# A change to a kernel

A Trainium2 kernel in Tile. Each change is traced through the code before it is run; then its result is given, and at the end why.

## The inputs

From the reference program:

~~~python
D_MODEL = 1024
BATCH = 1
SEQ = 512
DEPTH = 2
GRID_W = 64
CTX_LEN = 256
CHUNK = 64
GLA_HEADS = 4
GLA_DK = 64
GLA_DV = 128
GLA_GATE_RANK = 16
GLA_GATE_TAU = 16.0
ATT_Q_HEADS = 8
ATT_KV_HEADS = 2
ATT_HEAD_DIM = 64
ATT_GROUP = ATT_Q_HEADS // ATT_KV_HEADS
ROPE_AXIS_DIM = ATT_HEAD_DIM // 2
ROPE_THETA = 10000.0
Q_BLOCK = 128
HGRN_HEADS = 8
HGRN_DF = 128
HGRN_DV = D_MODEL // HGRN_HEADS
D_FF = ((8 * D_MODEL + 3 * 256 - 1) // (3 * 256)) * 256
EVEN_SIZES = (GLA_HEADS * GLA_DK, GLA_HEADS * GLA_DK, GLA_HEADS * GLA_DV, GLA_HEADS * GLA_DV, 2 * GLA_GATE_RANK,
              ATT_Q_HEADS * ATT_HEAD_DIM, ATT_KV_HEADS * ATT_HEAD_DIM, ATT_KV_HEADS * ATT_HEAD_DIM)
ODD_SIZES = (HGRN_HEADS * HGRN_DF,) * 3 + (HGRN_HEADS * HGRN_DV,) * 2
EVEN_MIX = GLA_HEADS * GLA_DV + ATT_Q_HEADS * ATT_HEAD_DIM
ODD_MIX = HGRN_HEADS * HGRN_DV
kernel_name = 'hybrid_gla_gqa_hgrn2_prefix_dit'
_drawn_inputs = setup_inputs
def setup_inputs(seed: int = 0) -> dict:
    key = jax.random.key(seed)
    ks = iter(jax.random.split(key, 32))
    n_even, n_odd = (DEPTH + 1) // 2, DEPTH // 2
    D = D_MODEL
    def nrm(shape, scale):
        return scale * jax.random.normal(next(ks), shape, jnp.float32)
    def gain(shape):
        return 1.0 + nrm(shape, 0.02)
    return {
        'x': nrm((BATCH, SEQ, D), 1.0),
        'c': nrm((BATCH, D), 1.0),
        'ctx': nrm((BATCH, CTX_LEN, D), 1.0),
        'c_ctx': nrm((D,), 1.0),
        'mod_w': nrm((DEPTH, D, 6 * D), D ** -0.5),
        'mod_b': nrm((DEPTH, 6 * D), 0.02),
        'norm_pre_mix': gain((DEPTH, D)),
        'norm_post_mix': gain((DEPTH, D)),
        'norm_pre_ffn': gain((DEPTH, D)),
        'norm_post_ffn': gain((DEPTH, D)),
        'even_w_in': nrm((n_even, D, sum(EVEN_SIZES)), D ** -0.5),
        'gla_w_gate': nrm((n_even, 2, GLA_GATE_RANK, GLA_HEADS * GLA_DK), GLA_GATE_RANK ** -0.5),
        'gla_b_gate': nrm((n_even, 2, GLA_HEADS * GLA_DK), 0.02),
        'gla_out_norm': gain((n_even, GLA_DV)),
        'att_q_norm': gain((n_even, ATT_HEAD_DIM)),
        'att_k_norm': gain((n_even, ATT_HEAD_DIM)),
        'even_w_out': nrm((n_even, EVEN_MIX, D), EVEN_MIX ** -0.5),
        'odd_w_in': nrm((n_odd, D, sum(ODD_SIZES)), D ** -0.5),
        'hgrn_lower_bounds': nrm((2, DEPTH, HGRN_HEADS * HGRN_DF), 0.1),
        'hgrn_out_norm': gain((n_odd, HGRN_DV)),
        'odd_w_out': nrm((n_odd, ODD_MIX, D), ODD_MIX ** -0.5),
        'ffn_w_gate': nrm((DEPTH, D, D_FF), D ** -0.5),
        'ffn_w_up': nrm((DEPTH, D, D_FF), D ** -0.5),
        'ffn_w_down': nrm((DEPTH, D_FF, D), D_FF ** -0.5),
    }
def setup_inputs(seed=0):
    import zlib
    import numpy as np
    out = dict(_drawn_inputs(seed))
    spreads = {}
    factors = {'norm_post_mix': 3.838,
     'norm_pre_ffn': 3.491,
     'norm_post_ffn': 12.474,
     'gla_b_gate': 8.0,
     'gla_out_norm': 5.807,
     'att_q_norm': 8.0,
     'att_k_norm': 8.0,
     'hgrn_lower_bounds': 32.142,
     'hgrn_out_norm': 200.0}
    for name, (base, spread) in spreads.items():
        noise = np.random.default_rng([zlib.crc32(name.encode()), seed]).standard_normal(out[name].shape)
        drawn = base * np.exp(spread * noise) if base else spread * noise
        out[name] = jnp.asarray(drawn.astype(out[name].dtype))
    for name, factor in factors.items():
        out[name] = (out[name] * factor).astype(out[name].dtype)
    return out
~~~

## The kernel

This version passes the check below. Parts that the changes do not touch are left out, as marked.

~~~python
from contextlib import ExitStack
import concourse.bass as bass
import concourse.tile as tile
from concourse import mybir
from concourse._compat import with_exitstack
from concourse.masks import make_identity
F32 = mybir.dt.float32
F32R = mybir.dt.float32r
BF16 = mybir.dt.bfloat16
U8 = mybir.dt.uint8
AF = mybir.ActivationFunctionType
ALU = mybir.AluOpType
AX = mybir.AxisListType
PSUM = bass.MemoryType.PSUM
P = 128
D = 1024
KD = D // P
SEQ = 512
CTX = 256
NT = SEQ + CTX
NTT = NT // P
LT = SEQ // P
DFF = 2816
NFC = DFF // P
EPS = 1e-6
WU = 1024
AHEAD = 3
ORDER = "q kv qk0 v0 c0 prep l0 qk1 v1 g0 c1 r0 l1 g1"
LATE = 1
RD = (18, 20, 22)
MW = (2, 5, 8, 11, 14)
ACCP = 1
FILL0 = 4
R_C, R_CC, R_NPM, R_MB, R_NQM, R_NPF, R_NQF, R_BG, R_LB, R_GG, R_HG, R_END = 0, 8, 16, 32, 128, 144, 160, 176, 180, 212, 213, 214
class Split:
    def __init__(self, net, latpool):
        self.net, self.latpool, self.tiles = net, latpool, {}
    def at(self, i, k, tok):
        r = int(tok.start >= SEQ)
        if r not in self.tiles:
            pool, n = (self.net.hc, CTX) if r else (self.latpool, SEQ)
            self.tiles[r] = [
                pool.tile([P, KD, n], F32R, tag=f"h{x}{r}", bufs=1, name=f"h{x}{r}") for x in "HL"
            ]
        return self.tiles[r][i][:, k, tok.start - SEQ * r : tok.stop - SEQ * r]
    def hl(self, k, tok):
        return self.at(0, k, tok), self.at(1, k, tok)
class Net:
    def __init__(self, ctx, tc, I, out, dbg=None):
        self.tc, self.nc, self.I, self.out, self.dbg = tc, tc.nc, I, out, dbg or {}
        tc.nc.scalar.preload_act_table_set("silu_and_others")
        self.turn = 0
        pool = lambda name, bufs=1, **k: ctx.enter_context(tc.tile_pool(name=name, bufs=bufs, **k))
        self.cst = pool("cst")
        self.wp = pool("wp")
        self.hc = pool("hc")
        self.sm = pool("sm", 4)
        self.ps = pool("ps", space=PSUM)
        self.dr = pool("dr", space=bass.MemoryType.DRAM)
    def pool(self, name, bufs=1):
        return self.tc.tile_pool(name=name, bufs=bufs, reuse_waits="tile")
    def open_pool(self, name, side="left"):
        return self.tc.alloc_tile_pool(name=name, bufs=1, side=side, reuse_waits="tile")
    def mm_tile(self, name):
        return self.ps.tile([P, 1024], F32, tag="mm", bufs=2, name=name)
    def sc_tile(self, name, which=None):
        if which is None:
            self.turn = which = 1 - self.turn
        return self.ps.tile([P, 512], F32, tag=f"sc{which}", bufs=1, name=name)
    def tr_tile(self, name):
        return self.ps.tile([P, 512], F32, tag="tr", bufs=2, name=name)
    def dump(self, name, ap):
        if name in self.dbg:
            self.nc.sync.dma_start(out=self.dbg[name], in_=ap)
    def constants(self):
        nc, I, cst = self.nc, self.I, self.cst
        self.ident = cst.tile([P, P], F32, name="ident")
        make_identity(nc, self.ident)
        self.neghalf = cst.tile([P, 1], F32, name="neghalf")
        nc.gpsimd.memset(self.neghalf, -0.5)
        self.one = cst.tile([P, 1], F32, name="one")
        nc.gpsimd.memset(self.one, 1.0)
        self.col = cst.tile([P, R_END], F32, name="col")
# ... lines 84 to 92 left out
        self.scT = cst.tile([P, KD, 32], F32, name="scT")
# ... lines 94 to 98 left out
        )
        self.modcol, self.gates = {}, {}
    def col_rows(self, nm, r0, r1, parts):
        rows = self.wp.tile([P, WU], F32, tag="mraw", bufs=2, name=nm)[: r1 - r0, :P]
        for at, src, n in parts:
            self.nc.scalar.dma_start(out=rows[at - r0 : at - r0 + n, :], in_=src)
        pt = self.tr_tile(f"pt_{nm}")
        self.nc.tensor.transpose(pt[:, 0 : r1 - r0], rows, self.ident[0 : r1 - r0, 0 : r1 - r0])
        self.nc.vector.tensor_copy(self.col[:, r0:r1], pt[:, 0 : r1 - r0])
    def late_constants(self):
        nc, I, cst = self.nc, self.I, self.cst
# ... lines 110 to 120 left out
        self.masks = cst.tile([P, 5, 32], U8, name="masks")
        mf = self.wp.tile([P, WU], F32, tag="mraw", bufs=2, name="masks_f")[:, :160].rearrange("p (m i) -> p m i", m=5)
        nc.scalar.dma_start(out=mf, in_=I["const_masks"])
        nc.vector.tensor_copy(self.masks, mf)
    def lower_bounds(self):
        nc, cst = self.nc, self.cst
        a0 = self.col[:, R_LB : R_LB + 32].rearrange("p (d l k) -> p d l k", d=2, l=2)
        tmp = self.wp.tile([P, WU], F32, tag="mraw", bufs=2, name="lb_tmp")
# ... lines 129 to 139 left out
        self.lb = cst.tile([P, 2, 8], F32, name="lb")
        nc.vector.tensor_tensor(s, e[:, :, 0, :], e[:, :, 1, :], op=ALU.add)
        nc.vector.tensor_tensor(self.lb, s, e[:, :, 0, :], op=ALU.subtract)
        self.lb1 = cst.tile([P, 2, 8], F32, name="lb1")
        nc.vector.tensor_scalar(self.lb1, self.lb, -1.0, 1.0, op0=ALU.mult, op1=ALU.add)
        self.nlb1 = cst.tile([P, 2, 8], F32, name="nlb1")
        nc.vector.tensor_scalar(self.nlb1, self.lb1, -1.0, None, op0=ALU.mult)
    def mod_tiles(self, l, ms):
        for m in ms:
            self.modcol[l, m] = self.cst.tile([P, 2, 8], F32, name=f"modcol{l}{m}")
    def mod_loads(self, l, ms, k, pool, bufs):
        us = []
        for m in ms:
            u = (pool or self.wp).tile([P, WU], F32, tag="mraw", bufs=bufs, name=f"mraw{l}{m}{k}")
            self.nc.sync.dma_start(out=u, in_=self.I["mod_w"][l, k * P : (k + 1) * P, m * D : (m + 1) * D])
            us.append(u)
        return us
    def mod_cols(self, l, acc, n, outs):
        nc = self.nc
        rows = self.wp.tile([P, WU], F32, tag="mraw", bufs=2, name="modrows")[:, :n]
        nc.vector.tensor_copy(rows, acc)
        pt = self.tr_tile("modT")
        nb = n // P
        for b in range(nb):
# ... lines 164 to 173 left out
    def mod_group(self, l, ms, which=None, pool=None, bufs=2):
        self.mod_tiles(l, ms)
        n = 256 * len(ms)
        per = 4 // len(ms)
        acc = self.sc_tile("mod_acc", which)[:, :n]
        for k in range(KD):
            us = self.mod_loads(l, ms, k, pool, bufs)
            for j in range(4):
                self.nc.tensor.matmul(
                    acc[32 * j : 32 * j + 32, :],
                    self.scT[:, k, :],
                    us[j // per][:, (j % per) * n : (j % per) * n + n],
                    start=(k == 0),
                    stop=(k == KD - 1),
                    tile_position=(0, 32 * j),
                )
        self.mod_cols(l, acc, n, [(m, r, 0, per * i, r, per) for i, m in enumerate(ms) for r in range(2)])
    def mod_vec(self, pool, l, jobs):
        nc = self.nc
        ms = sorted({m for m, _ in jobs})
        accs = [pool.tile([P, D], F32, tag="macc", bufs=2, name=f"macc{l}{m}{r}") for m, r in jobs]
        for k in range(KD):
            for m, u in zip(ms, self.mod_loads(l, ms, k, None, 2)):
                for a, (mm, r) in zip(accs, jobs):
                    s = self.scT[:, k, r : r + 1]
                    if mm != m:
# ... lines 200 to 216 left out
    def mod_m(self, l, m):
        return self.modcol[l, m]
    def affine(self, l, m_scale, row, streams=2):
        a = self.cst.tile([P, 2, 8], F32, name=f"aff{l}{m_scale}")
        gain = self.col[:, row + 8 * l : row + 8 * l + 8]
        self.nc.vector.scalar_tensor_tensor(
            a[:, :streams],
            self.mod_m(l, m_scale)[:, :streams],
            1.0,
            gain[:, None, :].to_broadcast([P, streams, 8]),
            op0=ALU.add,
            op1=ALU.mult,
        )
        return a
    def gate_rows(self, l, m, row, streams=2):
        nc = self.nc
        n = 8 * streams
        gc = self.sm.tile([P, 2, 8], F32, tag="gc", bufs=2, name=f"gc{l}{m}")[:, :streams]
        gain = self.col[:, row + 8 * l : row + 8 * l + 8]
        nc.vector.tensor_tensor(gc, self.mod_m(l, m)[:, :streams], gain[:, None, :].to_broadcast([P, streams, 8]), op=ALU.mult)
        pt = self.tr_tile(f"gcT{l}{m}")
        nc.tensor.transpose(pt[0:n, 0:P], gc.rearrange("p r k -> p (r k)"), self.ident)
        gt = self.wp.tile([P, WU], F32, tag="mraw", bufs=2, name=f"gt{l}{m}")[0:n, :P]
        nc.vector.tensor_copy(gt, pt[0:n, 0:P])
        self.gates[l, m] = self.dr.tile([streams, D], F32, name=f"gd{l}{m}")
        nc.scalar.dma_start(out=self.gates[l, m].rearrange("r (k p) -> (r k) p", p=P), in_=gt)
    def gate_row(self, pool, l, m, r):
        gv = pool.tile([P, D], F32, tag="gv", bufs=2, name=f"gv{l}{m}{r}")
        self.nc.scalar.dma_start(out=gv, in_=self.gates[l, m][r : r + 1, :].to_broadcast([P, D]))
        return gv
    def rstd(self, ss, n, w=1):
        nc = self.nc
        ms = self.sm.tile([P, w], F32, tag=f"ms{w}", name="ms")
        nc.vector.tensor_scalar(ms, ss, 1.0 / n, EPS, op0=ALU.mult, op1=ALU.add)
        rs = self.sm.tile([P, w], F32, tag=f"rs{w}", name="rs")
        nc.gpsimd.tensor_tensor(rs, ms, self.neghalf.to_broadcast([P, w]), op=ALU.pow)
        return rs
    def sumsq(self, pool, src):
        junk = self.wp.tile([P, D], BF16, tag="mraw", bufs=2, name="junk")
        ss = self.sm.tile([P, 1], F32, tag="ss", name="ss")
        self.nc.scalar.activation(junk, src, AF.Square, accum_out=ss)
        return ss
    def pre_norm(self, pool, t, xt, A, B, h):
# ... lines 260 to 262 left out
        xn = pool.tile([P, D], F32, tag="xn", bufs=2, name=f"xn{t}")
        nc.vector.tensor_scalar(xn, xt, rs, None, op0=ALU.mult)
        tok = slice(t * P, (t + 1) * P)
        for hf in range(2):
            pt = self.tr_tile(f"hT{t}{hf}")
            f = pool.tile([P, 4, P], F32, tag="hf", bufs=2, name=f"hf{t}{hf}")
            for kk in range(4):
# ... lines 270 to 277 left out
    def put(self, h, k, tok, f):
        H, L = h.hl(k, tok)
        self.nc.scalar.copy(H, f)
        self.nc.vector.tensor_tensor(L, f, H.bitcast(F32), op=ALU.subtract)
    def post_norm(self, pool, y, x, gv):
        nc = self.nc
        rs = self.rstd(self.sumsq(pool, y), D)
        tmp = pool.tile([P, D], F32, tag="xn", bufs=2, name="pn")
        nc.vector.scalar_tensor_tensor(tmp, y, rs, gv, op0=ALU.mult, op1=ALU.mult)
        nc.vector.tensor_tensor(x, x, tmp, op=ALU.add)
    def unit(self, src, k, n, pool=None):
        nc = self.nc
        raw = self.wp.tile([P, WU], F32, tag="raw", bufs=3, name="raw")
        H = (pool or self.wp).tile([P, WU], F32R, tag="wH", bufs=4, name="wH")
        L = (pool or self.wp).tile([P, WU], F32R, tag="wL", bufs=4, name="wL")
        m = k * n
        rv = raw[:, :m].rearrange("p (k n) -> p k n", k=k)
        nc.sync.dma_start(out=rv, in_=src)
        nc.scalar.copy(H[:, :m], raw[:, :m])
        nc.vector.tensor_tensor(L[:, :m], raw[:, :m], H[:, :m].bitcast(F32), op=ALU.subtract)
        return H[:, :m].rearrange("p (k n) -> p k n", k=k), L[:, :m].rearrange("p (k n) -> p k n", k=k)
    def unit_cols(self, w, c0, n=P):
        return self.unit(w[:, c0 : c0 + n].rearrange("(k p) m -> p k m", p=P), KD, n)
    def mm3(self, out, stat, mov, first, last):
        mm = self.nc.tensor.matmul
        mm(out, stat[0], mov[0], start=first, stop=False)
        mm(out, stat[0], mov[1], start=False, stop=False)
        mm(out, stat[1], mov[0], start=False, stop=last)
    def gemm_T(self, pt, W, h, groups, o=0):
        for t0, n in groups:
            for k in range(KD):
                self.mm3(
                    pt[:, t0 - o : t0 - o + n],
                    (W[0][:, k, :], W[1][:, k, :]),
                    h.hl(k, slice(t0, t0 + n)),
                    k == 0,
                    k == KD - 1,
                )
    def nat_units(self, w, c0, n, half):
        src = w[half * 512 : half * 512 + 512, c0 : c0 + n].rearrange("(k p) m -> p k m", p=P)
        if 4 * n <= WU:
            return [self.unit(src, 4, n)]
        return [self.unit(src[:, 2 * q : 2 * q + 2, :], 2, n) for q in range(2)]
    def gemm_nat(self, w, c0, n, h, tiles, evac, psum=None, us=None):
        us = us or self.nat_units(w, c0, n, 0) + self.nat_units(w, c0, n, 1)
        kp = KD // len(us)
        for t0 in tiles:
            pt = (psum or self.mm_tile)("nat").rearrange("p (a b) -> p a b", a=2)
            for a in range(2):
                tok = slice((t0 + a) * P, (t0 + a + 1) * P)
                for k in range(KD):
                    W = us[k // kp]
# ... lines 330 to 336 left out
            evac(t0, pt)
    def acc_part(self, units, act, tiles, ys, first, end=None):
        nc = self.nc
        n = len(units)
        for i, t in enumerate(tiles):
            if i % 2 == ACCP:
                pt = self.mm_tile("acc")
                pts = [pt[:, :512], pt[:, 512:]]
                outs = [(slice(0, D), pt)]
# ... lines 346 to 366 left out
    def rows_unit(self, w, c, pool=None):
        return self.unit(w[c * P : (c + 1) * P, :].rearrange("p (o n) -> p o n", o=1), 1, D, pool)
    def scan(self, pool, nm, arr, q, ksum, dscale, f, nt, hpp, V, Sf0, Sb0, final, o_evac):
        nc = self.nc
        N = nt * P
# ... lines 372 to 374 left out
        def rowp(hh):
            return slice(kd * hh, kd * hh + kd)
        def rowt(hh):
            return kd * hh if hpp > 1 else 0
        CT = pool.tile([P, ns, 32], F32, tag="CT", bufs=2, name=f"CT{nm}")
# ... lines 380 to 401 left out
        while b < P:
            qk = pool.tile([P, 2, N], F32, tag="qk", bufs=4, name=f"qk{nm}{b}")
            src = arr[:, 0, :]
            inap = bass.AP(
                tensor=src.tensor, offset=src.offset, ap=[src.ap[0], [N, 2], [2 * b, N // (2 * b)], [2 * N + b, 2], [1, b]]
            )
            nc.scalar.copy(qk.rearrange("p a (n h o) -> p a n h o", h=2, o=b), inap)
# ... lines 409 to 424 left out
        ST = pool.tile([P, ns, P], F32, tag="qk" if hpp > 1 else "ST", bufs=4 if hpp > 1 else 1, name=f"ST{nm}")
# ... lines 426 to 450 left out
        for d, S0, a in ((0, Sf0, 0), (1, Sb0, 2)):
# ... lines 452 to 454 left out
            kn = pool.tile([P, len(steps), P], F32, tag="kn", bufs=1 if hpp > 1 else 2, name=f"kn{nm}{d}")
            prev = S0
            if prev is not None:
                states[d][order[0]] = prev
            pt = self.tr_tile(f"knp{nm}{d}")
            for i, t in enumerate(steps):
                nc.tensor.transpose(pt[:, i * P : (i + 1) * P], arr[:, a, t * P : (t + 1) * P], self.ident)
            nc.scalar.copy(kn, pt[:, : len(steps) * P].rearrange("p (s i) -> p s i", s=len(steps)))
            pd = self.sc_tile(f"pd{nm}{d}").rearrange("p (s v) -> p s v", s=4)
            for i, t in enumerate(steps):
                for hh in range(hpp):
                    nc.tensor.matmul(
                        pd[rowp(hh), i, :], kn[:, i, rowp(hh)], V(t, hh), start=True, stop=True, tile_position=(0, rowt(hh))
                    )
            for i, t in enumerate(steps):
                S = pool.tile([P, P], F32, tag="S", bufs=10, name=f"S{nm}{d}{t}")
# ... lines 471 to 477 left out
        for hh, t0, n in groups:
            po = self.tr_tile(f"po{nm}").rearrange("p (s v) -> p s v", s=4)
            for t in range(t0, t0 + n):
                terms = [(ST[:, hh * nt + t, :], V(t, hh))]
                for d, a in ((0, 3), (1, 1)):
                    S = states[d].get(t)
# ... lines 484 to 488 left out
        return ends
    def even_mixer(self, h, mix, zu, last):
        nc, I = self.nc, self.I
        w = I["even_w_in"][0]
        natq = mix.tile([P, NTT, 512], F32, name="natq")
        natk = mix.tile([P, NTT, 256], F32, name="natk")
        gv = mix.tile([P, NTT, 512], F32, name="gvo")
        tiles = (4, 0, 2)
        groups = ((0, 512), (512, 256))
        def q_part(n):
            return natq.rearrange("p t (m n e) -> p t m n e", m=4, n=2)[:, :, :, n, :]
        mg = self.pool("mixg")
        mixg = mg.__enter__()
        gqk = [mixg.tile([P, NT], F32, tag=f"gqk{x}", bufs=1, name=f"gqk{2 * x}") for x in range(2)]
        og = [p.tile([P, NTT, 256], F32, name=f"og{c}") for c, p in enumerate((mixg, mix))]
        tp = self.open_pool("gate")
        zn = tp.tile([P, NTT, 32], F32, name="zn")
        zT = tp.tile([32, NT], F32, name="zT")
        def ev_z(t0, pt):
            nc.scalar.copy(zn[:, t0 : t0 + 2, :], pt[:, :, 0:32])
            nc.scalar.copy(q_part(0)[:, t0 : t0 + 2], pt[:, :, 32:288].rearrange("p t (m e) -> p t m e", m=4))
        with self.tc.issue_after(last):
            self.gemm_nat(w, 1536, 288, h, tiles, ev_z, us=zu)
        wg = tp.tile([32, 2, 256], F32, name="wg")
        nc.gpsimd.memset(wg, 0.0)
        for d in range(2):
            nc.scalar.dma_start(out=wg[16 * d : 16 * d + 16, d, :], in_=I["gla_w_gate"][0, d])
        for g in range(0, NTT, 4):
            pt = self.tr_tile("zTp")
            n = min(4, NTT - g)
            for i in range(n):
                nc.tensor.transpose(pt[0:32, i * P : (i + 1) * P], zn[:, g + i, :], self.ident)
# ... lines 521 to 526 left out
        def ev_q(t0, pt):
            nc.scalar.copy(q_part(1)[:, t0 : t0 + 2], pt[:, :, :256].rearrange("p t (m e) -> p t m e", m=4))
        def ev_kv(t0, pt):
            nc.scalar.copy(natk[:, t0 : t0 + 2, :], pt[:, :, :256])
        gp = self.open_pool("gla")
        gq, gk, ends = {}, {}, {}
        def qk(c):
            for x in (c, c + 2):
                pt = self.mm_tile(f"gqk{x}")
                self.gemm_T(pt, self.unit_cols(w, x * P), h, groups)
                t = gqk[x // 2] if c == 0 else mixg.tile([P, NT], F32, tag=f"gqk{x // 2}", bufs=1, name=f"gqk{x}")
                if x < 2:
                    nc.scalar.mul(t, pt[:, :NT], 0.125)
                    gq[c] = t
                else:
                    nc.scalar.copy(t, pt[:, :NT])
                    gk[c] = t
        def values(c):
            def ev_v(t0, pt):
                nc.scalar.copy(gv[:, t0 : t0 + 2, 256 * c : 256 * c + 256], pt[:, :, :256])
            self.gemm_nat(w, 512 + 256 * c, 256, h, tiles, ev_v)
        def job(c, i):
            t0, nt = ((LT, 2), (0, LT))[i]
            ends[c] = self.gla_job(gp, c, t0, nt, fs[c][i], gq[c], gk[c], gv, ends.get(c))
        def gates(c):
            def eo(t0, pt):
                nc.scalar.activation(og[c][:, t0 : t0 + 2, :], pt[:, :, :256], AF.Silu)
            self.gemm_nat(w, 1024 + 256 * c, 256, h, tiles, eo)
        def readout(c, tiles=tiles):
            for t0 in tiles:
                cs = slice(256 * c, 256 * c + 256)
                o = gv[:, t0 : t0 + 2, cs].rearrange("p t (h v) -> p t h v", h=2)
                sq = self.wp.tile([P, WU], F32, tag="mraw", bufs=2, name="sq")[:, :512]
                nc.scalar.activation(sq.rearrange("p (t n) -> p t n", t=2), gv[:, t0 : t0 + 2, cs], AF.Square)
                ss = self.sm.tile([P, 4], F32, tag="ss4", name="ss4")
                nc.vector.tensor_reduce(ss, sq.rearrange("p (x v) -> p x v", v=P), axis=AX.X, op=ALU.add)
                rs = self.rstd(ss, P, 4)
                rb = rs.rearrange("p (t h) -> p t h", t=2)[:, :, :, None].to_broadcast([P, 2, 2, P])
                nc.vector.tensor_tensor(o, o, rb, op=ALU.mult)
                nc.vector.tensor_tensor(gv[:, t0 : t0 + 2, cs], gv[:, t0 : t0 + 2, cs], og[c][:, t0 : t0 + 2, :], op=ALU.mult)
        def att_q():
            self.gemm_nat(w, 1536 + 288, 256, h, tiles, ev_q)
        def att_kv():
            self.gemm_nat(w, 1536 + 544, 256, h, tiles, ev_kv)
        for step in ORDER.split():
            {
                "qk0": lambda: qk(0), "qk1": lambda: qk(1), "v0": lambda: values(0), "v1": lambda: values(1),
                "c0": lambda: job(0, 0), "l0": lambda: job(0, 1), "c1": lambda: job(1, 0), "l1": lambda: job(1, 1),
                "q": att_q, "kv": att_kv, "prep": lambda: self.att_prep(mixg, natq, natk),
                "g0": lambda: gates(0), "g1": lambda: gates(1), "r0": lambda: readout(0),
            }[step]()
        gp.release()
        mg.__exit__(None, None, None)
        self.dump("glao", gv)
        with self.pool("att") as ap:
            cat = Split(self, h.latpool)
            def heads_done(j, o, tok):
                self.put(cat, 4 + j, tok, o)
            self.attention(ap, natq, natk, heads_done, {i: (lambda t=t: readout(1, (t,))) for i, t in zip(RD, tiles)})
            self.gated_T(ap, lambda t, hh: gv[:, t, hh * P : (hh + 1) * P], 4, R_GG, cat, ((4, 2), (0, 4)))
            self.mod_group(0, (4,), 1)
        return cat
    def gla_gates(self, mixg, tp, c, zT, wg):
        nc = self.nc
        self.tc.keep_in_program_order(nc.scalar.preload_act_table_set("natural_log_exp_and_others"))
        fs = []
        for t0, N in ((SEQ, CTX), (0, SEQ)):
            f = mixg.tile([P, 2, N], F32, tag=f"glaf{c}{t0}", bufs=1, name=f"glaf{c}{t0}")
            for d in range(2):
# ... lines 596 to 598 left out
                am = tp.tile([P, 2, SEQ], F32, tag="am", bufs=2, name="am")
# ... lines 600 to 608 left out
    def gla_job(self, gp, c, t0, nt, f, gq, gk, gv, states):
        nc = self.nc
        N = nt * P
        tok = slice(t0 * P, t0 * P + N)
        nm = f"g{c}{t0}"
        arr = gp.tile([P, 4, N], F32, tag="arr", bufs=2, name=f"arr{nm}")
# ... lines 615 to 619 left out
        def V(t, hh):
            return gv[:, t0 + t, (2 * c + hh) * P : (2 * c + hh + 1) * P]
        def evac(hh, t, n, po):
            nc.scalar.copy(gv[:, t0 + t : t0 + t + n, (2 * c + hh) * P : (2 * c + hh + 1) * P], po)
        s0 = states or (None, None)
        return self.scan(gp, nm, arr, q, k, 2.0, f, nt, 2, V, s0[0], s0[1], t0 >= LT, evac)
    def gated_T(self, pool, src, nh, grow, cat, groups):
        nc = self.nc
        gain = self.col[:, grow : grow + 1]
        for hh in range(nh):
            for t0, n in groups:
                pt = self.tr_tile("catT")
                for i in range(n):
                    nc.tensor.transpose(pt[:, i * P : (i + 1) * P], src(t0 + i, hh), self.ident)
                tok = slice(t0 * P, (t0 + n) * P)
                cf = pool.tile([P, 512], F32, tag="cf", bufs=2, name="cf")
                nc.vector.tensor_scalar(cf[:, : n * P], pt[:, : n * P], gain, None, op0=ALU.mult)
                self.put(cat, hh, tok, cf[:, : n * P])
    def att_prep(self, mixg, natq, natk):
        nc, I = self.nc, self.I
        tab = self.wp.tile([P, WU], F32, tag="mraw", bufs=2, name="rope")
        cs = tab[:, :256].rearrange("p (t c e) -> p t c e", t=LT, c=2)
        gn = tab[:, 256:384].rearrange("p (i e) -> p i e", i=2)
        nc.scalar.dma_start(out=cs, in_=I["const_rope"])
        nc.scalar.dma_start(out=gn[:, 0, :], in_=I["att_q_norm"].to_broadcast([P, 64]))
        nc.scalar.dma_start(out=gn[:, 1, :], in_=I["att_k_norm"].to_broadcast([P, 64]))
        tab2 = self.wp.tile([P, WU], F32, tag="mraw", bufs=2, name="rope2")
        rot = mixg.tile([P, 2, 2, LT, 64], F32, tag="glaf00", bufs=1, name="rot")
        gc, gs = rot[:, 0], rot[:, 1]
        for g in range(2):
            gv = gn[:, g, :].rearrange("p (e o) -> p e o", o=2)[:, None, :, :].to_broadcast([P, LT, 32, 2])
            cb, sb = (cs[:, :, i, :][:, :, :, None].to_broadcast([P, LT, 32, 2]) for i in range(2))
            gcv, gsv = (x[:, g].rearrange("p t (e o) -> p t e o", o=2) for x in (gc, gs))
# ... lines 653 to 655 left out
        for i, t in enumerate((4, 5, 0, 1, 2, 3)):
            u = (tab[:, 384:], tab2[:, :640])[i % 2].rearrange("p (h e) -> p h e", e=64)
            parts = [
                (i, x.rearrange("p (h e) -> p h e", e=64), slice(lo, lo + n), n)
                for i, x, lo, n in ((0, natq[:, t, :], 0, 8), (1, natk[:, t, 0:128], 8, 2))
            ]
            ss = self.sm.tile([P, 10], F32, tag="ss10", name="ss10")
# ... lines 663 to 666 left out
            for g, x, hs, n in parts:
                nc.vector.tensor_tensor(x, x, rs[:, hs][:, :, None].to_broadcast([P, n, 64]), op=ALU.mult)
                if t >= LT:
                    nc.vector.tensor_tensor(x, x, gn[:, g, :][:, None, :].to_broadcast([P, n, 64]), op=ALU.mult)
                    continue
                xv = x.rearrange("p h (e o) -> p h e o", o=2)
                uv = u[:, hs, :].rearrange("p h (e o) -> p h e o", o=2)
                sb = gs[:, g, t, :].rearrange("p (e o) -> p e o", o=2)[:, None, :, :].to_broadcast([P, n, 32, 2])
                nc.vector.tensor_tensor(uv, xv[:, :, :, ::-1], sb, op=ALU.mult)
                nc.vector.tensor_tensor(x, x, gc[:, g, t, :][:, None, :].to_broadcast([P, n, 64]), op=ALU.mult)
                nc.vector.tensor_tensor(x, x, u[:, hs, :], op=ALU.add)
    def attention(self, ap, natq, natk, done, between):
        nc, I = self.nc, self.I
        kv, qs = {}, {}
        for r, n in ((1, CTX), (0, SEQ)):
            kv[r] = [ap.tile([P, 2, n], F32R, tag=f"k{x}{r}", name=f"k{x}{r}") for x in "HL"]
            qs[r] = ap.tile([P, 8, n], F32R, tag=f"qs{r}", name=f"qs{r}")
        half = (slice(0, 64), slice(64, P))
        def keys(g, gn):
            kH, kL = kv[int(g >= LT)]
            pk = self.tr_tile("kT")[:, : gn * P]
            for i in range(gn):
                nc.tensor.transpose(pk[:, i * P : (i + 1) * P], natk[:, g + i, 0:128], self.ident)
            for n in range(2):
                for to in (n, 1 - n):
                    nc.scalar.mul(kH[half[to], n, :], pk[half[n]], -0.125)
                    nc.vector.scalar_tensor_tensor(
                        kL[half[to], n, :], pk[half[n]], -0.125, kH[half[n], n, :].bitcast(F32), op0=ALU.mult, op1=ALU.subtract
                    )
        def q_of(t):
            r = int(t >= LT)
            return qs[r], slice((t - r * LT) * P, (t - r * LT + 1) * P)
        def queries(t):
            q, tok = q_of(t)
            pt = self.tr_tile("qT")
            for m in range(4):
                nc.tensor.transpose(pt[:, m * P : (m + 1) * P], natq[:, t, m * P : (m + 1) * P], self.ident)
            pv = pt.rearrange("p (m i) -> p m i", m=4)
            for n in range(2):
                H = q[half[n], 4 * n : 4 * n + 4, tok]
                nc.scalar.copy(H, pv[half[n]])
                nc.vector.tensor_tensor(q[half[1 - n], 4 * n : 4 * n + 4, tok], pv[half[n]], H.bitcast(F32), op=ALU.subtract)
        keys(LT, NTT - LT)
        for t in range(LT, NTT):
            queries(t)
        meanwhile = {MW[0]: lambda: keys(0, LT)}
        meanwhile.update({MW[1 + t]: (lambda t=t: queries(t)) for t in range(LT)})
        def probs(hd, t):
            n = hd // 4
            q, tok = q_of(t)
            s = self.mm_tile("S")
            kn = 0
            for r in (0, 1) if t < LT else (1,):
                m = (SEQ, CTX)[r]
                for i, k in enumerate(kv[r]):
                    nc.tensor.matmul(s[:, kn : kn + m], q[:, hd, tok], k[:, n, :], start=(i == 0), stop=(i == 1))
                kn += m
            mx = self.sm.tile([P, 1], F32, tag="amx", name="amx")
            nc.vector.tensor_reduce(mx, s[:, :kn], axis=AX.X, op=ALU.min)
            p = ap.tile([P, NT], F32, tag="prob", bufs=4, name="prob")
            sm = self.sm.tile([P, 1], F32, tag="asm", name="asm")
            nc.scalar.activation(p[:, :kn], s[:, :kn], AF.Exp, bias=mx, scale=-1.0, accum_out=sm)
            r = self.sm.tile([P, 1], F32, tag="ars", name="ars")
            nc.vector.reciprocal(r, sm)
            nc.vector.tensor_scalar(p[:, :kn], p[:, :kn], r, None, op0=ALU.mult)
            return p, kn
        def turned(p, kn):
            pT = ap.tile([P, NTT, P], F32, tag="probT", bufs=4, name="probT")
            nch = kn // P
            for g in range(0, nch, 4):
                pn = min(4, nch - g)
                pt = self.tr_tile("pT")
                for i in range(pn):
                    nc.tensor.transpose(pt[:, i * P : (i + 1) * P], p[:, (g + i) * P : (g + i + 1) * P], self.ident)
                dst = pT[:, g : g + pn, :]
                src = pt[:, : pn * P].rearrange("p (c i) -> p c i", c=pn)
                if g == 0:
                    nc.scalar.copy(dst, src)
                else:
                    nc.vector.tensor_copy(dst, src)
            return pT
        pos = {}
        def values(j, t, pTs):
            t0, n = (0, LT) if t < LT else (LT, NTT - LT)
            kt = range(NTT) if t < LT else range(LT, NTT)
            if t == t0:
                pos[j] = self.sc_tile("attO", 0)
            po = pos[j]
            cs = slice((t - t0) * P, (t - t0 + 1) * P)
            for ci, c in enumerate(kt):
                for a in range(2):
                    vs = 128 + 64 * (j // 2)
                    nc.tensor.matmul(
                        po[64 * a : 64 * a + 64, cs],
                        natk[:, c, vs : vs + 64],
                        pTs[a][:, ci, :],
                        start=(ci == 0),
                        stop=(ci == len(kt) - 1),
                        tile_position=(0, 64 * a),
                    )
            if t == t0 + n - 1:
                tok = slice(t0 * P, (t0 + n) * P)
                done(j, po[:, : n * P], tok)
        items = [(j, t, a) for ts in (range(LT, NTT), range(LT)) for j in range(4) for t in ts for a in range(2)]
        ps, pTs, late = {}, {}, []
        for i in range(len(items) + AHEAD):
            for x in (meanwhile, between):
                if i in x:
                    x[i]()
            if i < len(items):
                j, t, a = items[i]
                ps[i] = probs(2 * j + a, t)
            if i >= AHEAD:
                j, t, a = items[i - AHEAD]
                pTs[a] = turned(*ps.pop(i - AHEAD))
                if a:
                    late.append((j, t, pTs))
                    pTs = {}
            while len(late) > (LATE if i < len(items) + AHEAD - 1 else 0):
                values(*late.pop(0))
    def odd_mixer(self, h, mix):
        nc, I = self.nc, self.I
        w = I["odd_w_in"][0]
        fi = mix.tile([P, NTT, D], F32, name="fio")
        for c0 in range(0, D, 256):
            def ev(t0, pt, c0=c0):
                nc.scalar.copy(fi[:, t0 : t0 + 2, c0 : c0 + 256], pt[:, :, :256])
            self.gemm_nat(w, 3 * D + c0, 256, h, (4, 0, 2), ev)
        with self.pool("hg") as gp:
            ones = gp.tile([P, CTX], F32, tag="ones", name="ones")
            nc.gpsimd.memset(ones, 1.0)
            def prep(hd):
                f = gp.tile([P, 2, SEQ], F32, tag="f", bufs=2, name=f"f{hd}")
                arr = gp.tile([P, 4, SEQ], F32, tag="arr", bufs=2, name=f"arr{hd}")
                ks = gp.tile([P, SEQ], F32, tag="ks", bufs=2, name=f"ks{hd}")
                S0 = []
                for d in range(2):
                    pt = self.mm_tile(f"ff{hd}{d}")
                    self.gemm_T(pt, self.unit_cols(w, (1 + d) * D + hd * P), h, ((512, 256), (0, 512)))
                    sg = gp.tile([P, NT], F32, tag="sg", bufs=2, name="sg")
                    nc.scalar.activation(sg, pt[:, :NT], AF.Sigmoid)
                    lb, lb1, nlb1 = (x[:, d, hd : hd + 1] for x in (self.lb, self.lb1, self.nlb1))
                    fc = gp.tile([P, CTX + 1], F32, tag="fc", bufs=2, name="fc")
                    kc = gp.tile([P, CTX], F32, tag="kc", bufs=2, name="kc")
                    nc.vector.tensor_scalar(fc[:, :CTX], sg[:, SEQ:], lb1, lb, op0=ALU.mult, op1=ALU.add)
                    nc.vector.tensor_scalar(kc, sg[:, SEQ:], nlb1, lb1, op0=ALU.mult, op1=ALU.add)
                    nc.vector.tensor_scalar(f[:, d, :], sg[:, :SEQ], lb1, lb, op0=ALU.mult, op1=ALU.add)
                    nc.vector.tensor_scalar(arr[:, 2 * d, :], sg[:, :SEQ], nlb1, lb1, op0=ALU.mult, op1=ALU.add)
                    pr = gp.tile([P, CTX], F32, tag="pr", bufs=1, name="pr")
                    if d == 0:
                        nc.vector.memset(pr[:, CTX - 1 : CTX], 1.0)
                        nc.vector.tensor_tensor_scan(
                            pr[:, 0 : CTX - 1][:, ::-1], fc[:, 1:CTX][:, ::-1], ones[:, 1:CTX], 1.0, op0=ALU.mult, op1=ALU.mult
                        )
                    else:
                        nc.vector.memset(pr[:, 0:1], 1.0)
                        nc.vector.tensor_tensor_scan(
                            pr[:, 1:CTX], fc[:, 0 : CTX - 1], ones[:, 1:CTX], 1.0, op0=ALU.mult, op1=ALU.mult
                        )
                    nc.vector.tensor_tensor(kc, kc, pr, op=ALU.mult)
                    pk = self.tr_tile("kcT")
                    for i in range(2):
                        nc.tensor.transpose(pk[:, i * P : (i + 1) * P], kc[:, i * P : (i + 1) * P], self.ident)
                    kn = gp.tile([P, CTX], F32, tag="kcn", bufs=2, name="kcn")
                    nc.scalar.copy(kn, pk[:, :CTX])
                    pS = self.sc_tile("S0")
                    for i in range(2):
                        nc.tensor.matmul(
                            pS[:, :P], kn[:, i * P : (i + 1) * P], fi[:, LT + i, hd * P : (hd + 1) * P], start=(i == 0), stop=(i == 1)
                        )
                    S = gp.tile([P, P], F32, tag="S0", bufs=4, name=f"S0{hd}{d}")
                    nc.scalar.copy(S, pS[:, :P])
                    S0.append(S)
                pq = self.mm_tile(f"fq{hd}")
                self.gemm_T(pq, self.unit_cols(w, hd * P), h, ((0, 512),))
                q = gp.tile([P, SEQ], F32, tag="q", bufs=2, name=f"q{hd}")
                nc.scalar.activation(q, pq[:, :SEQ], AF.Sigmoid)
                nc.vector.tensor_tensor(q, q, pq[:, :SEQ], op=ALU.mult)
                nc.vector.tensor_tensor(ks, arr[:, 0, :], arr[:, 2, :], op=ALU.add)
                nc.vector.tensor_tensor(arr[:, 1, :], q, f[:, 1, :], op=ALU.mult)
                nc.vector.tensor_tensor(arr[:, 3, :], q, f[:, 0, :], op=ALU.mult)
                return arr, q, ks, f, S0
            def head(hd, arr, q, ks, f, S0):
                def V(t, hh):
                    return fi[:, t, hd * P : (hd + 1) * P]
                def evac(hh, t0, n, po):
                    o = fi[:, 0:LT, hd * P : (hd + 1) * P]
                    nc.scalar.copy(o, po)
                    sq = gp.tile([P, LT, P], F32, tag="sq", bufs=1, name="sq")
                    nc.vector.tensor_tensor(sq, o, o, op=ALU.mult)
                    ss = self.sm.tile([P, LT], F32, tag="ss4", name="ss4")
                    nc.vector.tensor_reduce(ss, sq, axis=AX.X, op=ALU.add)
                    rs = self.rstd(ss, P, LT)
                    nc.vector.tensor_tensor(o, o, rs[:, :, None].to_broadcast([P, LT, P]), op=ALU.mult)
                self.scan(gp, f"h{hd}", arr, q, ks, 1.0, f, LT, 1, V, S0[0], S0[1], False, evac)
            def gate(c0):
                def eo(t0, pt):
                    s = self.wp.tile([P, WU], F32, tag="mraw", bufs=2, name="silu")[:, :512].rearrange("p (a n) -> p a n", a=2)
                    nc.scalar.activation(s, pt[:, :, :256], AF.Sigmoid)
                    nc.vector.tensor_tensor(s, s, pt[:, :, :256], op=ALU.mult)
                    o = fi[:, t0 : t0 + 2, c0 : c0 + 256]
                    nc.vector.tensor_tensor(o, o, s, op=ALU.mult)
                self.gemm_nat(w, 4 * D + c0, 256, h, (0, 2), eo)
            ready = prep(0)
            for hd in range(8):
                nxt = prep(hd + 1) if hd < 7 else None
                if hd == 7:
                    for c0 in (0, 256, 512):
# ... lines 875 to 878 left out
        with self.pool("ro") as rp:
            cat = Split(self, h.latpool)
            self.gated_T(rp, lambda t, hh: fi[:, t, hh * P : (hh + 1) * P], 8, R_HG, cat, ((0, 4),))
        return cat
    def post_pre(self, pp, y, t, gvs, xsrc, xdst, nxt):
        nc = self.nc
        xt = pp.tile([P, D], F32, tag="xt", bufs=2, name=f"xr{t}")
        nc.sync.dma_start(out=xt, in_=xsrc(t))
        self.post_norm(pp, y, xt, gvs[0 if t < LT else 1])
        if xdst is not None:
            nc.sync.dma_start(out=xdst(t), in_=xt)
        if nxt is not None:
            A, B, h = nxt
            self.pre_norm(pp, t, xt, A, B, h)
    def out_proj(self, wop, pp, w, cat, tiles, end):
        units = [self.rows_unit(w, c) if c < 4 else self.rows_unit(w, c, wop) for c in range(KD)]
        for t0 in range(0, len(tiles), 2):
            pair = tiles[t0 : t0 + 2]
            pts = [self.mm_tile("oproj") for _ in pair]
            for cs in ((0, 1, 2, 3), (4, 5, 6, 7)) if t0 == 0 else (range(KD),):
                for t, pt in zip(pair, pts):
                    tok = slice(t * P, (t + 1) * P)
                    for hf in range(2):
                        n = slice(hf * 512, hf * 512 + 512)
                        for c in cs:
# ... lines 904 to 909 left out
                            )
            for t, pt in zip(pair, pts):
                end(pt, t)
    def ffn(self, fp, yp, l, h, tiles, early, end, extra=iter(())):
        nc, I = self.nc, self.I
        wg, wu, wd = I["ffn_w_gate"][l], I["ffn_w_up"][l], I["ffn_w_down"][l]
        n = len(tiles) * P
        groups = ((0, 512), (512, 256)) if n > 512 else ((0, 512),)
        ys = {t: yp.tile([P, D], F32, tag=f"y{t}", name=f"yf{t}") for t in tiles}
        parts = [2] * 9 + [4]
        def fill(c):
            if c >= FILL0:
                next(extra, None)
        def act(gH, gL, i, tok, pg, pu):
            m = tok.stop - tok.start
            s = fp.tile([P, NT], F32, tag="sil", bufs=2, name="sil")[:, :m]
            nc.scalar.activation(s, pg, AF.Silu)
            nc.vector.tensor_tensor(s, s, pu, op=ALU.mult)
            nc.scalar.copy(gH[:, i, tok], s)
            nc.vector.tensor_tensor(gL[:, i, tok], s, gH[:, i, tok].bitcast(F32), op=ALU.subtract)
        def gate_up(c0, np_):
            tiles_ = []
            for i in range(np_):
                if i % 2 == 0:
                    gH = fp.tile([P, 2, NT], F32R, tag="gH", bufs=3, name="gH")
                    gL = fp.tile([P, 2, NT], F32R, tag="gL", bufs=3, name="gL")
# ... lines 936 to 938 left out
            if c0 == 0:
# ... lines 940 to 947 left out
                rest = [g for g in groups if g != early] if n > 512 else ((256, 256),)
            r0, r1 = rest[0][0], rest[-1][0] + rest[-1][1]
            for i in range(np_):
                c = c0 + i
                gH, gL, ii = tiles_[i]
                u = us.get(i)
                pg = self.mm_tile("pg")
                self.gemm_T(pg, u[0] if u else self.unit_cols(wg, c * P), h, rest)
                pu = self.mm_tile("pu")
                self.gemm_T(pu, u[1] if u else self.unit_cols(wu, c * P), h, rest)
                act(gH, gL, ii, slice(r0, r1), pg[:, r0:r1], pu[:, r0:r1])
                fill(c0)
            return [(gH[:, ii, :], gL[:, ii, :]) for gH, gL, ii in tiles_]
        def down(c0, np_, g):
            units = [self.rows_unit(wd, c0 + i) for i in range(np_)]
            self.acc_part(units, g, tiles, ys, c0 == 0, end if c0 + np_ == NFC else lambda y, t: fill(c0 + 2))
        c0 = 0
        prev = None
# ... lines 966 to 972 left out
    def run(self):
        nc, I, out = self.nc, self.I, self.out
        self.constants()
        x1 = self.dr.tile([NT, D], F32, name="x1")
        x2 = self.dr.tile([NT, D], F32, name="x2")
        def xin(t):
            return I["x"][0, t * P : (t + 1) * P, :] if t < LT else I["ctx"][0, (t - LT) * P : (t - LT + 1) * P, :]
        def xat(x):
            return lambda t: x[t * P : (t + 1) * P, :]
        order = (4, 5, 0, 1, 2, 3)
        lat = (0, 1, 2, 3)
        ha = self.open_pool("ha", "right")
        h = Split(self, ha)
        with self.pool("pre0") as pp:
            xT = pp.tile([P, KD, NT], F32, name="xT")
            for t in order:
                xt = pp.tile([P, D], F32, tag="xt", bufs=6, name=f"xt{t}")
# ... lines 990 to 992 left out
                for hf in range(2):
                    pt = self.tr_tile(f"xT{t}{hf}")
                    for kk in range(4):
                        k = hf * 4 + kk
# ... lines 997 to 1000 left out
            A = self.cst.tile([P, 2, 8], F32, name="aff01")
            B = self.mod_m(0, 0)
            zu = []
            for half in range(2):
                ks = slice(4 * half, 4 * half + 4)
                acc = self.sc_tile(f"mod_acc00{half}")[:, :256]
                for k in range(KD):
                    u = pp.tile([P, 2, 512], F32, tag="mraw", bufs=9, name=f"mraw00{half}{k}")
# ... lines 1009 to 1039 left out
            self.late_constants()
        def ender(pp, l, m, tiles, xsrc, xdst, nxt, latpool):
            if nxt is not None:
                nl, ns, nb, nrow = nxt
                h = Split(self, latpool)
            done = {}
            def gates():
                return {r: self.gate_row(pp, l, m, r) for r in ((0, 1) if len(tiles) > LT else (0,))}
            if (l, m) in self.gates:
                done["gv"] = gates()
            def end(y, t):
                if "nxt" not in done:
                    if "gv" not in done:
                        done["gv"] = gates()
                    done["nxt"] = nxt and (self.affine(nl, ns, nrow, 1 if ns == 4 and nl else 2), self.mod_m(nl, nb), h)
                self.post_pre(pp, y, t, done["gv"], xsrc, xdst if xdst(t) is not None else None, done["nxt"])
            return end, nxt and h
        def only_lat(f):
            return lambda t: f(t) if t < LT else None
# ... lines 1059 to 1067 left out
            def late_mods(l, jobs, gate=None):
                if l:
                    self.mod_tiles(l, [m for m, r in jobs if r == 0])
                else:
                    self.mod_tiles(l, (5,))
                yield from self.mod_vec(fp, l, jobs)
                if gate:
                    self.gate_rows(l, *gate)
# ... lines 1076 to 1095 left out
def tile_hybrid_backbone(ctx: ExitStack, tc: tile.TileContext, I, out, dbg=None):
    Net(ctx, tc, I, out, dbg).run()
_INS = [
# ... lines 1099 to 1115 left out
def kernel(**inputs):
# ... lines 1117 to 1122 left out
    arrays, I = {}, {}
    for n, a in src.items():
        a = np.ascontiguousarray(a)
        arrays[f"in_{n}_dram"] = a
        I[n] = nc.dram_tensor(f"in_{n}_dram", a.shape, mybir.dt.from_np(a.dtype), kind="ExternalInput").ap()
    out = nc.dram_tensor("out_0_dram", (1, SEQ, D), F32, kind="ExternalOutput").ap()
# ... lines 1129 to 1133 left out
~~~

## The check

Each version is built for the chip and then run in the instruction-level simulator with its race detector on. The run must end, and the outputs must be finite and agree with the reference within bounds. A version can fail by a data race, a semaphore race, a deadlock, NaN or inf, wrong values, a read of memory that it has not written, or a refusal by the build. The simulator fills memory that was never written with NaN and refuses most reads of bytes that still belong to an earlier tile. Tile gives a tile its slot at its first write; tiles of one tag take their slots in the order in which the code first writes them, while other ready work may be reordered; a deadlock over slots is found when the kernel is built. The race detector takes semaphore waits and drains, with what follows from them, as order. Queue order serves between TensorE's matmuls and transposes, except in the row-tile case below; on another engine it does not order a compute instruction's write after an earlier compute instruction's read, whatever the distance. It also counts as data races, when nothing orders them, two engines on one PSUM bank and 32-partition quadrant, reads included; two matmuls from different row tiles of one tiling mode into one bank and quadrant; and two Pool instructions in which different Q7 cores both read or both write the same 16 partitions, the cores being counted from each operand's start partition. A wait on an engine's compute instruction covers its earlier compute instructions. Most reads of SBUF or PSUM bytes last written under another tensor's name are refused, padding included.

## Change 1, to the kernel above

~~~diff
--- before.py
+++ after.py
@@ -25,10 +25,12 @@
 EPS = 1e-6
 WU = 1024
 AHEAD = 3
-ORDER = "q kv qk0 v0 c0 prep l0 qk1 v1 g0 c1 r0 l1 g1"
+ORDER = "q kv qk0 v0 c0 prep l0 qk1 v1 g0 c1 r0 l1"
 LATE = 1
+TA = (1,)
+G1 = 0
 RD = (18, 20, 22)
-MW = (2, 5, 8, 11, 14)
+MW = (5, 8, 11, 14)
 ACCP = 1
 FILL0 = 4
 R_C, R_CC, R_NPM, R_MB, R_NQM, R_NPF, R_NQF, R_BG, R_LB, R_GG, R_HG, R_END = 0, 8, 16, 32, 128, 144, 160, 176, 180, 212, 213, 214
@@ -287,7 +289,7 @@
         nc.vector.tensor_tensor(x, x, tmp, op=ALU.add)
     def unit(self, src, k, n, pool=None):
         nc = self.nc
-        raw = self.wp.tile([P, WU], F32, tag="raw", bufs=3, name="raw")
+        raw = self.wp.tile([P, WU], F32, tag="raw", bufs=2, name="raw")
         H = (pool or self.wp).tile([P, WU], F32R, tag="wH", bufs=4, name="wH")
         L = (pool or self.wp).tile([P, WU], F32R, tag="wL", bufs=4, name="wL")
         m = k * n
@@ -495,6 +497,7 @@
         gv = mix.tile([P, NTT, 512], F32, name="gvo")
         tiles = (4, 0, 2)
         groups = ((0, 512), (512, 256))
+        self.MIX = mix
         def q_part(n):
             return natq.rearrange("p t (m n e) -> p t m n e", m=4, n=2)[:, :, :, n, :]
         mg = self.pool("mixg")
@@ -582,7 +585,7 @@
             cat = Split(self, h.latpool)
             def heads_done(j, o, tok):
                 self.put(cat, 4 + j, tok, o)
-            self.attention(ap, natq, natk, heads_done, {i: (lambda t=t: readout(1, (t,))) for i, t in zip(RD, tiles)})
+            self.attention(ap, natq, natk, heads_done, {G1: lambda: gates(1), **{i: (lambda t=t: readout(1, (t,))) for i, t in zip(RD, tiles)}})
             self.gated_T(ap, lambda t, hh: gv[:, t, hh * P : (hh + 1) * P], 4, R_GG, cat, ((4, 2), (0, 4)))
             self.mod_group(0, (4,), 1)
         return cat
@@ -678,13 +681,13 @@
     def attention(self, ap, natq, natk, done, between):
         nc, I = self.nc, self.I
         kv, qs = {}, {}
+        AP=ap
         for r, n in ((1, CTX), (0, SEQ)):
-            kv[r] = [ap.tile([P, 2, n], F32R, tag=f"k{x}{r}", name=f"k{x}{r}") for x in "HL"]
+            kv[r] = [(self.MIX if r else ap).tile([P, 2, n], F32R, tag=f"k{x}{r}", name=f"k{x}{r}") for x in "HL"]
             qs[r] = ap.tile([P, 8, n], F32R, tag=f"qs{r}", name=f"qs{r}")
         half = (slice(0, 64), slice(64, P))
-        def keys(g, gn):
+        def keys(g, gn, pk):
             kH, kL = kv[int(g >= LT)]
-            pk = self.tr_tile("kT")[:, : gn * P]
             for i in range(gn):
                 nc.tensor.transpose(pk[:, i * P : (i + 1) * P], natk[:, g + i, 0:128], self.ident)
             for n in range(2):
@@ -696,9 +699,8 @@
         def q_of(t):
             r = int(t >= LT)
             return qs[r], slice((t - r * LT) * P, (t - r * LT + 1) * P)
-        def queries(t):
+        def queries(t, pt):
             q, tok = q_of(t)
-            pt = self.tr_tile("qT")
             for m in range(4):
                 nc.tensor.transpose(pt[:, m * P : (m + 1) * P], natq[:, t, m * P : (m + 1) * P], self.ident)
             pv = pt.rearrange("p (m i) -> p m i", m=4)
@@ -706,11 +708,12 @@
                 H = q[half[n], 4 * n : 4 * n + 4, tok]
                 nc.scalar.copy(H, pv[half[n]])
                 nc.vector.tensor_tensor(q[half[1 - n], 4 * n : 4 * n + 4, tok], pv[half[n]], H.bitcast(F32), op=ALU.subtract)
-        keys(LT, NTT - LT)
+        pk, pq = self.mm_tile("kT"), self.mm_tile("qT")
+        keys(LT, NTT - LT, pk[:, :CTX])
         for t in range(LT, NTT):
-            queries(t)
-        meanwhile = {MW[0]: lambda: keys(0, LT)}
-        meanwhile.update({MW[1 + t]: (lambda t=t: queries(t)) for t in range(LT)})
+            queries(t, pq[:, 512 * (t - LT) : 512 * (t - LT) + 512])
+        keys(0, LT, pk[:, 512:])
+        meanwhile = {MW[t]: (lambda t=t: queries(t, self.tr_tile("qT"))) for t in range(LT)}
         def probs(hd, t):
             n = hd // 4
             q, tok = q_of(t)
@@ -730,8 +733,8 @@
             nc.vector.reciprocal(r, sm)
             nc.vector.tensor_scalar(p[:, :kn], p[:, :kn], r, None, op0=ALU.mult)
             return p, kn
-        def turned(p, kn):
-            pT = ap.tile([P, NTT, P], F32, tag="probT", bufs=4, name="probT")
+        def turned(p, kn, a):
+            pT = ap.tile([P, NTT, P], F32, tag="probT", bufs=1, name="probT")
             nch = kn // P
             for g in range(0, nch, 4):
                 pn = min(4, nch - g)
@@ -740,7 +743,7 @@
                     nc.tensor.transpose(pt[:, i * P : (i + 1) * P], p[:, (g + i) * P : (g + i + 1) * P], self.ident)
                 dst = pT[:, g : g + pn, :]
                 src = pt[:, : pn * P].rearrange("p (c i) -> p c i", c=pn)
-                if g == 0:
+                if g == 0 or a in TA:
                     nc.scalar.copy(dst, src)
                 else:
                     nc.vector.tensor_copy(dst, src)
@@ -778,7 +781,7 @@
                 ps[i] = probs(2 * j + a, t)
             if i >= AHEAD:
                 j, t, a = items[i - AHEAD]
-                pTs[a] = turned(*ps.pop(i - AHEAD))
+                pTs[a] = turned(*ps.pop(i - AHEAD), a)
                 if a:
                     late.append((j, t, pTs))
                     pTs = {}
~~~

### Trace

1. Hunks in order.
 - Constants: `g1` leaves ORDER; `TA = (1,)` and `G1 = 0` are new; `MW` drops its first entry.
 - `unit`: tag `raw` goes from 3 to 2 slots of 4 KiB.
 - `even_mixer`: `self.MIX = mix`; `gates(1)` enters the `between` dict at key 0.
 - `attention`: `kH1`/`kL1` move from `ap` to `mix`. `keys` and `queries` take a PSUM slice, the early ones from two `mm` tiles. `keys(0, LT)` moves ahead of the loop.
 - `turned`: takes `a`; `probT` goes from 4 slots to 1; the second copy may go to ScalarE.

2. `MW` now has four entries and `MW[t]` is used for t = 0..3: 5, 8, 11, 14. Latent queries are built at those steps. Items: contexts give 4 j × 2 t × 2 a = 16, so the first latent `probs` is i = 16. `queries(3)` at i = 14 precedes it, and so does `keys(0, LT)`. Each `qs0` and `kv[0]` byte has a writer ahead of its reader.

3. Do the new PSUM slices fit? `mm_tile` is [P,1024] fp32, two banks. `pk[:, :CTX]` has 256 columns, in bank 0. `pk[:, 512:]` has 512 columns, in bank 1, and receives four transposes of 128. `pq[:, 0:512]` and `pq[:, 512:1024]` are one bank each. `keys` indexes `pk[half[n]]`, giving [64, gn·128] against `kH[half[to], n, :]` of 256 or 512. The shapes agree, and every column read is first transposed into. The two `mm` slots are taken in order pk, pq; all readers of both are printed before the next `mm` tile is requested. No slot cycle here.

4. Does moving `gates(1)` break `og[1]`, `h` or `cat`? `og` is `for c, p in enumerate((mixg, mix))`, so og[1] is in `mix`, which outlives `mg.__exit__`. `readout(0)` uses og[0] and runs in ORDER after `g0`. `readout(1, ...)` runs at 18, 20, 22, after i = 0. `h` tiles share tags with `cat`, bufs 1; `cat`'s tiles are created in `at`, first called by `put` in `done`, which comes after i = 0 in code order. Thus `h`'s last read precedes the first write of `cat`. The AF.Silu at i = 0 sits among Exp calls; the Trainium skill says the back end's pass places a table load before every activation needing one, so that costs time only.

5. Space: `mix` gains 2 tiles of 2·256·4 = 2048 bytes, 4 KiB; `raw` gives back 4 KiB; `ap` loses 4 KiB plus three `probT` slots of 6·128·4 = 3072 bytes, 9 KiB. There is no net growth in any phase. With `raw` at two slots, each raw tile is read only by its own copy and subtract, emitted directly in `unit`; no later reader holds it.

6. TA: `if g == 0 or a in TA` only changes which engine reads `pt` and writes `pT`. Latent a = 1 copies both groups on ScalarE. ScalarE may read PSUM and write fp32 SBUF. Closed by the operand rules.

7. `probT` with one slot. How many tiles must be alive together? Trip by trip, AHEAD = 3:
 - i = 3: item 0 is (0, 4, a=0). `pTs[0] = turned(...)`: tile T0 takes the slot at its copy.
 - i = 4: item 1 is (0, 4, a=1). `pTs[1] = turned(...)`: tile T1 needs the only slot at its first copy. `late` has one entry, and LATE = 1, so no `values` is emitted.
 - i = 5, 6: T2, T3 for (0, 5). At i = 6 `late` has length 2, so `values(0, 4, {0: T0, 1: T1})` is emitted.
 In the passing code four slots hold exactly T0..T3.

8. Can the scheduler bring T0's readers forward so that T0 is freed before T1 is written? T0's release depends on all its accessors. Its matmuls for t = 4 have `kt = range(4, 6)`, so two chunks: in code order (ci0,a0) reads T0, (ci0,a1) reads T1, (ci1,a0) reads T0, (ci1,a1) reads T1. The a0 matmuls themselves read nothing of T1, so data alone would let both go first.

9. Does anything hold them in code order? All four write `po[64 * a : 64 * a + 64, cs]`, one `sc0` tile of [P,512] fp32, a single 2 KiB bank with the same columns. Tile tracks dependencies of PSUM by bank within a tensor, and two TensorE instructions there get queue order. That makes (ci1,a0) follow (ci0,a1), although their partitions differ.

10. Chain: T1's first copy waits for T0's slot; T0's release needs (ci1,a0); (ci1,a0) follows (ci0,a1) in the bank; (ci0,a1) reads T1, which needs T1's copy. The cycle closes at the very first pair.

11. A middle pair, latent (0, 0): `kt = range(6)`, so twelve alternating matmuls; again ci1 of a0 sits behind ci0 of a1. The last pair (3, 3) has the same form, even though the final trip drains `late` to 0. LATE does not matter: the two tiles of one pair are already more than one slot.

12. Could it instead surface as stale data? Both names are distinct tiles of one tag, and the slot is given only after release, so T1 is not laid over T0 while readers are pending. The allocation stalls rather than overwrites. Slots are allotted when the kernel is built, so the stall is met before any simulated instruction.

13. Remaining places: `AP=ap` is unused. `turned(*ps.pop(i - AHEAD), a)` passes (p, kn, a), matching the new signature. `prob` keeps four slots for at most AHEAD + 1 = 4 live tiles.

14. Weighing: the moved gates, PSUM slices and key tiles close. The single `probT` slot against a pair read alternately by one accumulation bank is the finding. Some doubt remains over whether the bank order binds TensorE matmuls on disjoint partitions; were it by exact region, the a0 matmuls could be hoisted and the slot would turn over. The forecast is a slot deadlock found when the kernel is built.

Verdict before the run: it deadlocks (chance of passing: 10 in 100).

### Result

The version deadlocked.

~~~text
DeadlockException: Deadlock detected!
Tile probT_3436 (needed by I-3440, InstTensorCopy from kernel.py::747) is waiting for a slot of tag 'probT' (without tag= or offset=, a tile's tag is its name) of pool 'att' (bufs=1); all of that tag's slots are held by probT_3420.
Tile pT_3478 (needed by I-3479, InstMatmult from kernel.py::743) is waiting for a slot of tag 'tr' of pool 'ps' (bufs=2); all of that tag's slots are held by pT_3437, pT_3462.
Tile prob_3492 (needed by I-3494, InstActivation from kernel.py::731) is waiting for a slot of tag 'prob' (without tag= or offset=, a tile's tag is its name) of pool 'att' (bufs=4); all of that tag's slots are held by prob_3414, prob_3430, prob_3455, prob_3471.
Tile S_3536 (needed by I-3537, InstMatmult from kernel.py::725) is waiting for a slot of tag 'mm' of pool 'ps' (bufs=2); all of that tag's slots are held by S_3487, S_3512.
Tile raw_4890 (needed by I-4893, InstDMACopy from kernel.py::297) is waiting for a slot of tag 'raw' (without tag= or offset=, a tile's tag is its name) of pool 'wp' (bufs=2); all of that tag's slots are held by raw_4878, raw_4884.
If the tiles on a line above must be live at the same time, raise bufs= for their tag or give some of them another tag.
  line 1132, in kernel: with tile.TileContext(nc) as tc:
~~~

## Trying a fix

Steps 7 to 10 found this: `probT_3436`, the pair's second tile, waits at line 747 in pool `att` (bufs=1) for the slot held by `probT_3420`, the first. The interleaved `values` matmuls need both live, so the repair must supply two slots; reordering the matmuls would reach further.

~~~diff
--- before.py
+++ after.py
@@ -735,5 +735,5 @@
             return p, kn
         def turned(p, kn, a):
-            pT = ap.tile([P, NTT, P], F32, tag="probT", bufs=1, name="probT")
+            pT = ap.tile([P, NTT, P], F32, tag="probT", bufs=2, name="probT")
             nch = kn // P
             for g in range(0, nch, 4):
~~~

Two slots hold one pair. The next pair's first copy waits for `values` of the pair before it, printed later because LATE = 1. Those matmuls take no `tr`, `mm` or `probT` slot and need nothing of the next pair, so they can be scheduled first. The extra 3 KiB stays below the 9 KiB that the tag gave up. The remaining risk is a fault elsewhere in the change, in the moved gates or key tiles, hidden by the deadlock. Chance of passing: 87 in 100.

The patched version passed the check.

The run confirms that two `probT` slots let the build finish and the whole check pass, though the patched version was not run on a chip. The patch cures the fault and adds no order that two tiles do not need. It gives back one of the three dropped slots. Against four slots, a pair's copies can no longer run ahead of the previous pair's `values`. The moved gates and key tiles were not tested alone.

## Why change 1 failed

The rule comes from the code and the message: tiles that one chain of matmuls reads alternately "must be live at the same time" and need as many slots. What keeps the alternation is the order of the matmuls into one `po` bank, an edge that the message does not print. Before the change the same matmuls were protected by `bufs=4`, which also held a pair waiting in `late`.

On a chip. The build stops while the instructions are being ordered, so no program exists and nothing reaches a chip.

The trace in hindsight. Steps 7 to 10 decided it, and they hold. The numbering agrees. From `pT_3437` to `pT_3462` there are 25 numbers, against 16 from `pT_3462` to `pT_3478`; the nine more are those of `queries(0)` at i = 5, so `probT_3436` was made at i = 4, in the first pair, as step 10 said. Step 9's bank order rests on Tile's rule, and the message does not print that edge. The doubt in step 14, that the a0 matmuls could be hoisted and free the slot, is settled for this build: they did not free it. The patched version passed with two slots, so the pair is what must be live together; the pair waiting in `late` needs no slots beyond those.

To carry over. When a change lowers `bufs` of a tag, count the tiles of that tag that must be live together, such as those that an ordered chain of matmuls reads alternately into a single PSUM accumulator. Fewer slots than that is a slot deadlock at the first such set. Tiles queued behind them need slots of their own only if the consumer cannot be scheduled before they are written.
